# A change to a kernel

A Trainium2 kernel in raw Bass. Each change is traced through the code before it is run; then its result is given, and at the end why.

## The inputs

From the reference program:

~~~python
D_MODEL = 2048
BATCH = 1
SEQ = 1024
DEPTH = 1
D_MIX = D_MODEL
D_HGRN = D_MIX // 2
D_GLA = D_MIX - D_HGRN
HGRN_DK = 128
HGRN_HEADS = D_HGRN // HGRN_DK
HGRN_DV = D_HGRN // HGRN_HEADS
GLA_HEADS = 4
GLA_DK_TOTAL = D_GLA // 2
GLA_DK = GLA_DK_TOTAL // GLA_HEADS
GLA_DV = D_GLA // GLA_HEADS
GLA_GATE_RANK = 16
GLA_GATE_TAU = 16.0
PLE_DIM = 256
CHUNK = 64
EPS = 1e-6
IN_SPLITS = [D_HGRN, D_HGRN, D_HGRN, D_HGRN,
             GLA_DK_TOTAL, GLA_DK_TOTAL, D_GLA, D_GLA,
             GLA_GATE_RANK]
D_IN = sum(IN_SPLITS)
kernel_name = "hgrn2_gla_parallel_heads_ple"
_drawn_inputs = setup_inputs
def setup_inputs(seed: int = 0) -> dict:
    key = jax.random.key(seed)
    ks = jax.random.split(key, 16)
    f32 = jnp.float32
    nrm = lambda k, shape, s: (jax.random.normal(k, shape, f32) * s)
    gain = lambda k, shape: 1.0 + 0.02 * jax.random.normal(k, shape, f32)
    return {
        "x": jax.random.normal(ks[0], (BATCH, SEQ, D_MODEL), f32),
        "p": jax.random.normal(ks[1], (DEPTH, BATCH, SEQ, PLE_DIM), f32),
        "norm_mix_w": gain(ks[2], (DEPTH, D_MODEL)),
        "w_in": nrm(ks[3], (DEPTH, D_MODEL, D_IN), D_MODEL ** -0.5),
        "hgrn_lb": nrm(ks[4], (DEPTH + 1, D_HGRN), 0.1),
        "gla_gate_w2": nrm(ks[5], (DEPTH, GLA_GATE_RANK, GLA_DK_TOTAL), GLA_GATE_RANK ** -0.5),
        "gla_gate_b": nrm(ks[6], (DEPTH, GLA_DK_TOTAL), 0.01),
        "hgrn_norm_w": gain(ks[7], (DEPTH, D_HGRN)),
        "gla_norm_w": gain(ks[8], (DEPTH, D_GLA)),
        "w_out": nrm(ks[9], (DEPTH, D_MIX, D_MODEL), D_MIX ** -0.5),
        "ple_proj": nrm(ks[10], (DEPTH, PLE_DIM, D_MODEL), PLE_DIM ** -0.5),
        "ple_norm_w": gain(ks[11], (DEPTH, D_MODEL)),
        "ple_gate_norm_w": gain(ks[12], (DEPTH, D_MODEL)),
        "ple_gate_w": nrm(ks[13], (DEPTH, D_MODEL, D_MODEL), D_MODEL ** -0.5),
        "ple_gate_b": nrm(ks[14], (DEPTH, D_MODEL), 0.01),
        "final_norm_w": gain(ks[15], (D_MODEL,)),
    }
def setup_inputs(seed=0):
    import zlib
    import numpy as np
    out = dict(_drawn_inputs(seed))
    spreads = {}
    factors = {'norm_mix_w': 3.28,
     'hgrn_lb': 8.0,
     'gla_gate_b': 30.002,
     'hgrn_norm_w': 86.989,
     'gla_norm_w': 91.462,
     'ple_norm_w': 200.0,
     'ple_gate_norm_w': 64.0,
     'ple_gate_b': 200.0,
     'final_norm_w': 20.712}
    for name, (base, spread) in spreads.items():
        noise = np.random.default_rng([zlib.crc32(name.encode()), seed]).standard_normal(out[name].shape)
        drawn = base * np.exp(spread * noise) if base else spread * noise
        out[name] = __import__('jax').numpy.asarray(drawn.astype(out[name].dtype))
    for name, factor in factors.items():
        out[name] = (out[name] * factor).astype(out[name].dtype)
    return out
~~~

## The kernel

This version passes the check below. Parts that the changes do not touch are left out, as marked.

~~~python
from contextlib import ExitStack
import numpy as np
import concourse.bass as bass
from concourse import mybir
F32 = mybir.dt.float32
F32R = mybir.dt.float32r
U8 = mybir.dt.uint8
ALU = mybir.AluOpType
ACT = mybir.ActivationFunctionType
AX = mybir.AxisListType
P = 128
SEQ, D = 1024, 2048
KT = D // P
HALVES = 2
TH = SEQ // HALVES
C = 128
NC_ = TH // C
LEVELS = 7
NH, NG = 8, 4
HEADS = NH + NG
PLE = 256
# ... lines 22 to 27 left out
SLABS_H, SLABS_G = 4, 6
I_SLABS = NH * SLABS_H + NG * SLABS_G
E_SLABS, E_TILES = 2, KT
O_SLAB = I_SLABS + E_SLABS
G_SLAB = O_SLAB + KT
SLABS = G_SLAB + KT
E_TILE = I_SLABS
O_TILE = E_TILE + E_TILES
# ... lines 36 to 38 left out
SIGS = 3 * HEADS + KT
# ... lines 40 to 53 left out
class Steps:
# ... lines 55 to 65 left out
    def fresh(self):
        self.space()
        if self.n:
            self.eng.wait_ge(self.sem, self.n)
            self.eng.sem_clear(self.sem)
            self.n = 0
def build(nc, x, p, slabs, w_glr, w2, vec, lb_rows, masks, restart, ident_d, out, e_scratch):
    with ExitStack() as ctx:
# ... lines 74 to 77 left out
        act_hi = sb("act_hi", [P, KT, TH], F32R)
        act_lo = sb("act_lo", [P, KT, TH], F32R)
# ... lines 80 to 84 left out
        def unit(i, n=1):
            v = work[:, i:i + n, :]
            return v.rearrange("p n t -> p (n t)")
        v_feat = unit(0, 2)
        q_t, k_t, b_t = unit(2), unit(3), unit(4)
        qb, kt = unit(5), unit(6)
        junk = unit(5, 2)
        kt_pos = unit(7)
        v_pos = unit(8, 2)
# ... lines 94 to 99 stand in the diff
        mask_f32 = work[:, 17:21, :].rearrange("p n t -> p (n t)")[:, 0:LEVELS * TH // 2]
        glr_raw = work[:, 17:21, :].rearrange("p n t -> p (n t)")[:, 4 * TH - KT * RANK:]
        x_in = work[:, 0:16, :].rearrange("p (t a) n -> p t (a n)", t=4)
        glr_pos = x_lv[0]
        p_raw = unit(10, 2)
# ... lines 105 to 111 left out
        sq_sum = sb("sq_sum", [P, TH])
# ... lines 113 to 119 left out
        ident = sb("ident", [P, P])
        ones = sb("ones", [P, P])
        glr_w = sb("glr_w", [P, KT, 2 * RANK], F32R)
        state_h = sb("state_h", [P, NH * P])
        state_g = sb("state_g", [P, NG * 2 * P])
# ... lines 125 to 142 left out
        acc = [bank("acc0"), bank("acc1")]
        lv_ps = [bank("lv0"), bank("lv1")]
        so_ps = [bank("so0"), bank("so1")]
        tr_ps, ms_ps = bank("tr"), bank("ms")
# ... lines 147 to 160 left out
        acc_ready = sem("acc_ready")
        acc_free = [sem("acc_free0"), sem("acc_free1")]
# ... lines 163 to 169 left out
        qk_ready, dgps_ready, dg_ready = sem("qk_ready"), sem("dgps_ready"), sem("dg_ready")
        kttr_ready, ktpos_ready = sem("kttr_ready"), sem("ktpos_ready")
# ... lines 172 to 174 left out
        o_ready, o_copied, oss_ready = sem("o_ready"), sem("o_copied"), sem("oss_ready")
        ovar_ready, oy0_ready, on_ready = sem("ovar_ready"), sem("oy0_ready"), sem("on_ready")
        ontr_ready, y_ready = sem("ontr_ready"), sem("y_ready")
        p_loaded, ptr_ready, pT_hi, pT_lo = sem("p_loaded"), sem("ptr_ready"), sem("pT_hi"), sem("pT_lo")
        e_sq, e_added = sem("e_sq"), sem("e_added")
# ... lines 180 to 182 left out
        rows_ready, rvar_ready, ry0_ready = sem("rows_ready"), sem("rvar_ready"), sem("ry0_ready")
# ... lines 184 to 191 left out
        def tile_done(h, o):
            return h * TILES + (o + 3)
        def tile_free(h, half_no):
            return h * (TILES // 2) + (half_no + 2)
# ... lines 196 to 271 left out
        def _(pool):
# ... lines 273 to 283 left out
            for h in range(HALVES):
# ... lines 285 to 288 left out
                for k in range(KT - 2):
                    nc.gpsimd.tensor_copy(act_hi[:, k, :], feat[:, k, :]).then_inc(act_hi_ready, 1)
# ... lines 291 to 293 left out
        def _(pe):
# ... lines 295 to 298 left out
            def slab(h, s, par, half_no, hooks=None, act_from=None, last_use=False):
                hooks = hooks or {}
                pe.wait_ge(acc_free[par], h * (TILES // 2) + (half_no + 1))
                g = h * SLABS + s
                for k in range(KT):
                    if k % 8 == 0:
                        pe.wait_ge(w_hi_ready, g * 2 + (k // 8 + 1))
                        pe.wait_ge(w_lo_ready, g * 2 + (k // 8 + 3))
                    if act_from is not None:
                        pe.wait_ge(act_hi_ready, h * (3 * KT) + (act_from + k + 1))
                        pe.wait_ge(act_lo_ready, h * (3 * KT) + (act_from + k + 1))
                    cols = slice((k % 8) * P, (k % 8 + 1) * P)
                    last = passes(acc[par][:, :], w_hi[par][:, k // 8, cols], w_lo[par][:, k // 8, cols],
                                  act_hi[:, k, :], act_lo[:, k, :], k == 0, k == KT - 1)
                    if k == KT - 1:
                        last.then_inc(acc_ready, 1)
                    elif last_use and k % 4 == 3:
                        last.then_inc(act_free, 1)
                    if k in hooks:
                        hooks[k]()
            def v_transpose(R, nb, h, half_no):
                pe.wait_ge(glrt_ready, h + 1)
                pe.wait_ge(acc_free[nb - 1], tile_free(h, half_no))
                pe.wait_ge(y_ready, R + 1)
                for vb in range(nb):
                    for c in range(NC_):
                        last = nc.tensor.transpose((tr_ps, ms_ps)[vb][:, c * P:(c + 1) * P],
                                                   v_feat[:, vb * TH + c * C:vb * TH + (c + 1) * C], ident[:, :])
                last.then_inc(vtr_ready, 1)
            def k_transpose(R):
                pe.wait_ge(kt_ready, R + 1)
                pe.wait_ge(v_ready, R + 1)
                for c in range(NC_):
                    last = nc.tensor.transpose(tr_ps[:, c * P:(c + 1) * P], kt[:, c * C:(c + 1) * C], ident[:, :])
# ... lines 333 to 339 stand in the diff
                return so_ps[(c * nb) // NC_][:, (c * nb) % NC_ * P:((c * nb) % NC_ + nb) * P]
            def state_update(R, nb):
                pe.wait_ge(ktpos_ready, R + 1)
                pe.wait_ge(o_copied, R + 1)
                for c in range(NC_):
                    last = nc.tensor.matmul(so_view(nb, c), kt_pos[:, c * P:(c + 1) * P],
                                            v_pos[:, c * nb * P:(c + 1) * nb * P], start=True, stop=True)
                last.then_inc(su_ready, 1)
            def level(R, l):
                pe.wait_ge(lv_in, R * LEVELS + (l + 1))
                pe.wait_ge(masked, R * LEVELS + (l + 1))
                s = 1 << l
                for c in range(NC_):
                    xc = x_lv[l % 2][:, c * C:(c + 1) * C]
                    upper = xc.rearrange("p (n two s) -> p n two s", two=2, s=s)[:, :, 1, :]
                    last = nc.tensor.matmul(lv_ps[l % 2][:, c * 64:(c + 1) * 64].rearrange("p (n s) -> p n s", s=s),
                                            xc, upper, start=True, stop=True)
                last.then_inc(lv_ready, 1)
            def readout(R, nb):
                pe.wait_ge(masked, R * LEVELS + (LEVELS + 2))
                pe.wait_ge(s_ready, R + 1)
                pe.wait_ge(qb_ready, R + 1)
                for c in range(NC_):
                    nc.tensor.matmul(so_view(nb, c), attn[:, c * C:(c + 1) * C],
                                     v_pos[:, c * nb * P:(c + 1) * nb * P], start=True, stop=False)
                    last = nc.tensor.matmul(so_view(nb, c), qb[:, c * C:(c + 1) * C],
                                            s_in[:, c * nb * P:(c + 1) * nb * P], start=False, stop=True)
                last.then_inc(o_ready, 1)
            def o_transpose(R, nb, logit_no=None):
                pe.wait_ge(on_ready, R + 1)
                if logit_no is not None:
                    pe.wait_ge(ls_ready, logit_no)
                for vb in range(nb):
                    for c in range(NC_):
                        last = nc.tensor.transpose((tr_ps, ms_ps)[vb][:, c * P:(c + 1) * P],
                                                   on_pos[:, (c * nb + vb) * P:(c * nb + vb + 1) * P], ident[:, :])
                last.then_inc(ontr_ready, 1)
            def gate_logits(R, m):
                pe.wait_ge(dg_ready, R)
# ... lines 379 to 381 left out
            def levels(R, ls):
                return {k: (lambda l=l: level(R, l)) for k, l in ls}
            def hgrn_iteration(h, n, rec, first_hooks=None):
                r0 = h * HEADS + n
                hooks = first_hooks or [{}, {}, {}, {}]
                if rec:
                    R = r0 - 1
                    hooks[0] = {7: lambda: k_transpose(R), 15: lambda: state_update(R, 1)}
                    hooks[1] = levels(R, ((2, 0), (6, 1), (10, 2), (14, 3)))
                    hooks[2] = levels(R, ((2, 4), (6, 5), (10, 6)))
                    hooks[3] = {1: lambda: readout(R, 1), 11: lambda: o_transpose(R, 1)}
                hooks[3][15] = lambda: v_transpose(r0, 1, h, n * 2)
# ... lines 394 to 411 stand in the diff
            def transpose_x(h, k):
                if k >= len(ring):
                    pe.wait_ge(act_lo_ready, h * (3 * KT) + (k - len(ring) + 1))
                    pe.wait_ge(act_hi_ready, h * (3 * KT) + (k - len(ring) + 1))
                elif k == 0:
                    pe.wait_ge(xn_ready, h * 4 + 4)
                for t in range(4):
                    last = nc.tensor.transpose(ring[k % len(ring)][:, t * P:(t + 1) * P],
                                               x_in[:, t, k * P:(k + 1) * P], ident[:, :])
                last.then_inc(xt_ready, 1)
            def row_sums(h):
                pe.wait_ge(g2_ready, h * KT + KT)
                for t in range(4):
                    last = nc.tensor.matmul(ms_ps[:, t:t + 1], sq_sum[:, t * P:(t + 1) * P], ones[:, 0:1],
                                            start=True, stop=True)
                last.then_inc(fsum_ready, 1)
            def transpose_out(h, n):
# ... lines 429 to 431 left out
                for j in range(4):
                    last = nc.tensor.transpose(ring[n % 4][:, j * P:(j + 1) * P],
                                               feat[:, 4 * g + j, t * P:(t + 1) * P], ident[:, :])
                last.then_inc(ft_ready, 1)
            def glr_product(h):
# ... lines 437 to 439 left out
                for t in range(4):
                    cols = slice(t * 2 * RANK, (t + 1) * 2 * RANK)
                    for k in range(KT):
                        nc.tensor.matmul(ms_ps[:, cols], act_lo[:, k, t * P:(t + 1) * P], glr_w[:, k, :],
                                         start=(k == 0), stop=False)
                        last = nc.tensor.matmul(ms_ps[:, cols], act_hi[:, k, t * P:(t + 1) * P], glr_w[:, k, :],
                                                start=False, stop=(k == KT - 1))
                last.then_inc(glr_ready, 1)
            def glr_transpose(h):
                pe.wait_ge(glrpos_ready, h + 1)
                for t in range(4):
                    last = nc.tensor.transpose(tr_ps[:, t * P:(t + 1) * P], glr_pos[:, t * P:(t + 1) * P], ident[:, :])
                last.then_inc(glrtr_ready, 1)
            for k in range(len(ring)):
                transpose_x(0, k)
            for h in range(HALVES):
                hooks = [{k: (lambda k=k: transpose_x(h, k + len(ring))) for k in range(KT - len(ring))},
                         {15: lambda: glr_product(h)}, {}, {9: lambda: glr_transpose(h)}]
                if h:
                    hooks[1][2] = lambda: row_sums(h - 1)
                    for n, (j, k) in enumerate([(1, k) for k in (8, 10, 12, 14)]
                                               + [(2, k) for k in (4, 5, 7, 8, 10, 11, 13, 14)]
                                               + [(3, k) for k in (1, 3, 5, 7)]):
                        hooks[j][k] = lambda n=n: transpose_out(h - 1, n)
                hgrn_iteration(h, 0, False, hooks)
# ... lines 465 to 486 stand in the diff
                        pe.wait_ge(w_hi_ready, (h * SLABS + s) * 2 + 2)
                        pe.wait_ge(w_lo_ready, (h * SLABS + s) * 2 + 4)
                    pe.wait_ge(acc_free[par], h * (TILES // 2) + (o // 2 + 1))
                    cols = slice((e % 8) * P, (e % 8 + 1) * P)
                    for k in range(2):
                        last = passes(acc[par][:, :], w_hi[s % 2][:, k, cols], w_lo[s % 2][:, k, cols],
                                      act_hi[:, KT - 2 + k, :], act_lo[:, KT - 2 + k, :], k == 0, k == 1)
# ... lines 494 to 503 stand in the diff
                        def x_transpose(c=c, par=par):
                            pe.wait_ge(xb_loaded[par], (h * 8 + i) * 16 + 16)
                            pe.wait_ge(xt_copied, h * KT + (c + 1))
                            if first and par == 1:
                                pe.wait_ge(rvar_ready, h * 2 + 1)
                            for t in range(4):
# ... lines 510 to 516 stand in the diff
                    o_pair(i)
                o_pair(KT // 2 - 1, last=True)
                def g_pair(i, first=False, last=False):
                    for par in range(2):
                        hooks = {}
                        if first and par == 0:
                            def h_rows():
                                pe.wait_ge(h_added, h * KT + KT)
                                pe.wait_ge(xt_copied, h * KT + (KT + 2))
                                nc.tensor.matmul(ms_ps[:, :], ones[:, :], sq_sum[:, :], start=True,
                                                 stop=True).then_inc(rows_ready, 1)
                            hooks = {11: h_rows}
                        if last and par == 1 and h < HALVES - 1:
                            hooks = {k + 10: (lambda k=k: transpose_x(h + 1, k)) for k in range(len(ring))}
# ... lines 531 to 540 left out
        def _(act):
# ... lines 542 to 544 left out
            def split_weights(h, s, par, prev_tile):
                act.wait_ge(acc_ready, h * TILES + (prev_tile + 3))
                g = h * SLABS + s
                for j in range(2):
                    act.wait_ge(raw_loaded[j], g * 16 + 16)
                    nc.scalar.copy(w_hi[par][:, j, :], w_raw[j][:, :]).then_inc(w_hi_ready, 1)
            def softplus(h, no, src, ready_sem, ready_val, bias=None):
                act.wait_ge(ready_sem, ready_val)
                act.wait_ge(ls_ready, h * SIGS + (no + 1))
# ... lines 554 to 561 left out
            def rec_decays(R):
                act.wait_ge(kt_arg, R + 1)
                A(kt, kt, ACT.Exp).then_inc(kt_exp, 1)
                A(qb, b_t, ACT.Exp).then_inc(qb_exp, 1)
                A(e_last, b_t[:, C - 1:TH:C], ACT.Exp).then_inc(elast_ready, 1)
            def rec_level(R, l):
                act.wait_ge(lv_arg, R * LEVELS + (l + 1))
                A(x_lv[l % 2], x_lv[l % 2], ACT.Exp).then_inc(lv_exp, 1)
            def k_copy(R):
                act.wait_ge(kttr_ready, R + 1)
                nc.scalar.copy(kt_pos, tr_ps[:, :]).then_inc(ktpos_ready, 1)
                act.wait_ge(dgps_ready, R + 1)
                nc.scalar.copy(diag, ms_ps[:, 0:NC_]).then_inc(dg_ready, 1)
# ... lines 575 to 577 left out
            def v_copy(R, nb):
                act.wait_ge(vtr_ready, R + 1)
                v = v_pos[:, 0:NC_ * nb * P].rearrange("p (c b n) -> p c b n", b=nb, n=P)
                for vb in range(nb):
                    ins = nc.scalar.copy(v[:, :, vb, :], (tr_ps, ms_ps)[vb][:, :].rearrange("p (c n) -> p c n", n=P))
                    ins.then_inc(v_ready, 1) if vb == nb - 1 else st.mark(ins)
            def o_squares(R, nb):
                act.wait_ge(o_copied, R + 2)
# ... lines 586 to 593 left out
            def f_gate(h, n):
                softplus(h, n * 3, acc[1][:, :], acc_ready, tile_done(h, n * SLABS_H + 1))
                sigmoid(h, n * 3)
                act.wait_ge(f_ready, h * NH + (n + 1))
                A(t2, t2, ACT.Ln).then_inc(g_ready, 1)
            def hgrn_iteration(h, n):
                r0 = h * HEADS + n
# ... lines 601 to 616 left out
                split_weights(h, s + 3, 1, s + 1)
                rec_level(R, 6)
                f_gate(h, n)
                split_weights(h, s + 4, 0, s + 2)
                o_squares(R, 1)
# ... lines 622 to 628 stand in the diff
                sg = m * 3 + 3 * NH
                rec_decays(R)
                split_weights(h, s + 1, 1, s - 1)
                rec_level(R, 0)
                softplus(h, sg - 1, acc[1][:, :], acc_ready, tile_done(h, s - 1))
                sigmoid(h, sg - 1)
                k_copy(R)
                rec_level(R, 1)
                split_weights(h, s + 2, 0, s)
                v_copy_feat(h, s, 0, 0)
                for l in (2, 3, 4):
                    rec_level(R, l)
                split_weights(h, s + 3, 1, s + 1)
                rec_level(R, 5)
                v_copy_feat(h, s + 1, 1, 1)
                rec_level(R, 6)
                split_weights(h, s + 4, 0, s + 2)
                act.wait_ge(hv_ready, r0 + 1)
# ... lines 647 to 656 stand in the diff
                ins = A(ms_ps[:, :], work[:, bass.ds(c, 1), :].rearrange("p o n -> p (o n)"), ACT.Square,
                        accum_out=x_ss[:, bass.ds(c, 1)])
                ins.then_inc(xss_ready, 1) if last else st.mark(ins)
            def x_rsqrt(h):
                act.wait_ge(xvar_ready, h + 1)
# ... lines 662 to 664 left out
            def wait_act_free(h, stage_no, k):
                if k % 4 == 0:
                    if k < 12:
                        act.wait_ge(act_free, h * 6 + stage_no * 3 + (k // 4 + 1))
                    else:
                        act.wait_ge(acc_ready, tile_done(h, (G_TILE, TILES)[stage_no] - 1))
# ... lines 671 to 694 left out
            for h in range(HALVES):
                for k in range(KT):
# ... lines 697 to 699 left out
                    A(act_hi[:, k, :], ring[k % 5][:, :], ACT.Copy, scale=nmix[:, k:k + 1]).then_inc(act_hi_ready, 1)
# ... lines 701 to 709 left out
                nc.scalar.copy(glr_pos.rearrange("p (t n) -> p t n", t=4)[:, :, 0:2 * RANK],
                               ms_ps[:, 0:8 * RANK].rearrange("p (t n) -> p t n", t=4)).then_inc(glrpos_ready, 1)
# ... lines 712 to 717 left out
                nc.scalar.copy(glr_t[0:2 * RANK, :], tr_ps[0:2 * RANK, :]).then_inc(glrt_ready, 1)
                v_copy(h * HEADS, 1)
                st.fresh()
                with act.Fori(1, NH) as n:
                    hgrn_iteration(h, n)
# ... lines 723 to 744 stand in the diff
                        split_weights(h, O_SLAB, 0, E_TILE + 7)
                    act.wait_ge(acc_ready, tile_done(h, E_TILE + e))
                    if e >= 2:
                        act.wait_ge(e_stored[par], h * 128 + 16 * (e // 2))
                        act.wait_ge(e_added, h * E_TILES + (e - 1))
                    elif e == 0:
                        act.wait_ge(acc_free[1], tile_free(h, (I_SLABS - 1) // 2))
                    A((t1, t2)[par], acc[par][:, :], ACT.Square).then_inc(e_sq, 1)
# ... lines 753 to 759 stand in the diff
                act.wait_ge(acc_ready, tile_done(h, O_TILE - 1))
                act.wait_ge(act_hi_ready, h * (3 * KT) + (2 * KT - 2))
                for k in range(KT - 2, KT):
                    nc.scalar.copy(act_hi[:, k, :], feat[:, k, :]).then_inc(act_hi_ready, 1)
                rv = h * 2 + 1
# ... lines 765 to 769 left out
                def o_tile(i, par):
                    c = i * 2 + par
                    act.wait_ge(xbt_ready, h * KT + (c + 1))
                    nc.scalar.copy(xt_sb[par], (tr_ps, ms_ps)[par][:, :]).then_inc(xt_copied, 1)
                def h_square(i, par):
                    act.wait_ge(acc_free[par], tile_free(h, i + O_TILE // 2))
# ... lines 776 to 778 left out
                def split_h(k):
                    wait_act_free(h, 0, k)
                    act.wait_ge(h1_ready, h * KT + min(k + 1, KT))
                    A(act_hi[:, k, :], feat[:, k, :], ACT.Copy, scale=pgn[:, k:k + 1]).then_inc(act_hi_ready, 1)
# ... lines 783 to 835 left out
        def _(vec_e):
# ... lines 837 to 846 left out
            def log_sigmoid(h, no, src):
                vec_e.wait_ge(sp_ready, h * SIGS + (no + 1))
                st.wait()
                v.scalar_tensor_tensor(out=t2, in0=src, scalar=0.0, in1=t1, op0=ALU.min, op1=ALU.subtract
                                       ).then_inc(ls_ready, 1)
            def silu(h, sig_no, dst, src, scale, par):
                vec_e.wait_ge(sig_ready, h * SIGMOIDS + (sig_no + 1))
                v.scalar_tensor_tensor(out=dst, in0=src, scalar=scale, in1=t2, op0=ALU.mult, op1=ALU.mult
                                       ).then_inc(acc_free[par], 1)
            def rec_begin(R):
                b3 = b_t.rearrange("p (c n) -> p c n", n=C)
# ... lines 858 to 864 stand in the diff
            def level_arg(R, l):
                s = 1 << l
                blo, bup = halves_of(b_t, l)
                xlo, xup = halves_of(x_lv[l % 2], l)
                mid = blo[:, :, s - 1:s].to_broadcast([P, TH // (2 * s), s])
                st.mark(v.tensor_tensor(xlo, mid, blo, ALU.subtract))
                v.tensor_tensor(xup, bup, mid, ALU.subtract).then_inc(lv_arg, 1)
            def level_mul(R, l):
                vec_e.wait_ge(lv_exp, R * LEVELS + (l + 1))
                xlo, xup = halves_of(x_lv[l % 2], l)
                klo, _ = halves_of(k_t, l)
                _, qup = halves_of(q_t, l)
                st.mark(v.tensor_tensor(xlo, xlo, klo, ALU.mult))
                v.tensor_tensor(xup, xup, qup, ALU.mult).then_inc(lv_in, 1)
            def mask_level(R, l):
                vec_e.wait_ge(lv_ready, R * LEVELS + (l + 1))
                s = 1 << l
                st.space()
                st.wait()
                v.copy_predicated(halves_of(attn, l)[1], mask_sb[:, l, :].rearrange("p (n s) -> p n s", s=s),
                                  lv_ps[l % 2][:, 0:TH // 2].rearrange("p (n s) -> p n s", s=s)
                                  ).then_inc(masked, 1)
            def decayed(R):
                vec_e.wait_ge(kt_exp, R + 1)
                v.tensor_tensor(kt, kt, k_t, ALU.mult).then_inc(kt_ready, 1)
                vec_e.wait_ge(qb_exp, R + 1)
                v.tensor_tensor(qb, qb, q_t, ALU.mult).then_inc(qb_ready, 1)
            def state_chain(R, nb, state):
                w = nb * P
                st.mark(v.tensor_copy(s_in[:, 0:w], state))
                vec_e.wait_ge(su_ready, R + 1)
                vec_e.wait_ge(elast_ready, R + 1)
                for c in range(NC_):
                    st.wait()
                    dst = s_in[:, (c + 1) * w:(c + 2) * w] if c < NC_ - 1 else state
                    ps = so_ps[(c * nb) // NC_][:, (c * nb) % NC_ * P:((c * nb) % NC_ + nb) * P]
                    ins = v.scalar_tensor_tensor(out=dst, in0=s_in[:, c * w:(c + 1) * w], scalar=e_last[:, c:c + 1],
                                                 in1=ps, op0=ALU.mult, op1=ALU.add)
                    st.mark(ins) if c < NC_ - 1 else ins.then_inc(s_ready, 1)
            def o_copy(R, nb):
                w = nb * P
                vec_e.wait_ge(o_ready, R + 1)
                vec_e.wait_ge(dg_ready, R + 1)
# ... lines 908 to 960 left out
            def q_gate(h, n):
                log_sigmoid(h, n * 3 + 1, acc[0][:, :])
                silu(h, n * 3 + 1, q_t, acc[0][:, :], SCALE, 0)
                vec_e.wait_ge(acc_free[0], tile_free(h, n * 2 + 1))
            def g_first(h, i, par):
# ... lines 966 to 968 left out
                vec_e.wait_ge(acc_ready, tile_done(h, c + G_TILE))
                v.tensor_tensor(g_t, acc[par][:, :], r_h[:, :], ALU.mult).then_inc(acc_free[par], 1)
                vec_e.wait_ge(acc_free[par], tile_free(h, i + G_TILE // 2))
                v.tensor_scalar(g_t, g_t, gv[:, 0:1], None, ALU.add).then_inc(g_arg, 1)
            def g_rest(h, i, par):
# ... lines 974 to 976 left out
                v.scalar_tensor_tensor(out=g_m, in0=e_in[par], scalar=gv[:, 1:2], in1=r_e[:, :],
                                       op0=ALU.mult, op1=ALU.mult).then_inc(e_used, 1)
                vec_e.wait_ge(e_used, h * KT + (c + 1))
                log_sigmoid(h, c + 3 * HEADS, g_t)
                vec_e.wait_ge(sig_ready, h * SIGMOIDS + (c + (3 * NH + 2 * NG + 1)))
# ... lines 982 to 989 left out
                v.tensor_tensor(sq_sum[:, :], sq_sum[:, :], t1, ALU.add).then_inc(g2_ready, 1)
                vec_e.wait_ge(g2_ready, h * KT + (c + 1))
            def f_factors(h):
                vec_e.wait_ge(fsum_ready, h + 1)
                v.tensor_scalar(f_var, ms_ps[:, 0:4], 1.0 / D, EPS, ALU.mult, ALU.add).then_inc(fvar_ready, 1)
# ... lines 995 to 997 left out
            def f_scale(h, ns):
                for n in ns:
                    vec_e.wait_ge(ft_ready, h * 16 + (n + 1))
                    vec_e.wait_ge(out_stored[n % 4], h * 64 + (16 * (n // 4) + 16))
                    v.tensor_scalar(stage[n % 4], ring[n % 4][:, :], f_r[:, n // 4:n // 4 + 1], None, ALU.mult
                                    ).then_inc(ft_copied, 1)
            def rec_first(h, R, z_no, z_sig, z_dst):
                decayed(R)
                level_arg(R, 0)
# ... lines 1007 to 1013 stand in the diff
                mask_level(R, l)
                level_arg(R, l + 2)
                level_mul(R, l + 2)
            def hgrn_iteration(h, n):
                r0 = h * HEADS + n
# ... lines 1019 to 1024 left out
                vec_e.wait_ge(hv_ready, r0 + 1)
                f_gate(h, n)
                mask_level(R, LEVELS - 2)
                decay_sum(h, n)
                mask_level(R, LEVELS - 1)
                o_copy(R, 1)
                o_norm(R, 1)
# ... lines 1032 to 1038 stand in the diff
                s, sg, sig = m * SLABS_G + NH * SLABS_H, m * 3 + 3 * NH, m * 2 + 3 * NH
                head_constants(r0, m + NH, m)
                zb = rec_nb - 1
                rec_first(h, R, sg - 1, sig - 1, zs[:, zb * TH:(zb + 1) * TH])
                state_chain(R, rec_nb, state_h[:, (NH - 1) * P:NH * P] if rec_nb == 1
# ... lines 1044 to 1046 left out
                vec_e.wait_ge(lv_in, R * LEVELS + LEVELS)
                vec_e.wait_ge(acc_ready, tile_done(h, s + 2))
                v.tensor_copy(k_t, acc[0][:, :]).then_inc(acc_free[0], 1)
                for l in (LEVELS - 2, LEVELS - 1):
                    mask_level(R, l)
                vec_e.wait_ge(hv_ready, r0 + 1)
                vec_e.wait_ge(sp_ready, h * SIGS + (sg + 1))
# ... lines 1054 to 1056 left out
                vec_e.wait_ge(ls_ready, h * SIGS + (sg + 2))
                st.mark(v.tensor_tensor_scan(b_t, restart_sb[:, :], t2, 0.0, ALU.mult, ALU.add))
                st.wait()
                st.mark(v.tensor_scalar(b_t, b_t, 1.0 / TAU, None, ALU.mult))
                vec_e.wait_ge(acc_ready, tile_done(h, s + 3))
# ... lines 1062 to 1073 stand in the diff
            x_factors(0)
            for t in range(4):
                x_scale(t)
            vec_e.wait_ge(const_loaded, 16 * 6)
            st.mark(v.tensor_copy(mask_sb[:, :, :],
# ... lines 1079 to 1098 left out
            for h in range(HALVES):
# ... lines 1100 to 1114 left out
                vec_e.wait_ge(hv_ready, h * HEADS + 1)
# ... lines 1116 to 1124 left out
                        vec_e.wait_ge(s, h * 64 + 16)
                rec_begin(h * HEADS)
                st.fresh()
                with vec_e.Fori(1, NH) as n:
                    hgrn_iteration(h, n)
# ... lines 1130 to 1151 stand in the diff
                        vec_e.wait_ge(e_added, h * E_TILES + e)
# ... lines 1153 to 1172 stand in the diff
                def row_factors(no, dst):
                    vec_e.wait_ge(rows_ready, no)
                    v.tensor_scalar(t1, ms_ps[:, :], 1.0 / D, EPS, ALU.mult, ALU.add).then_inc(rvar_ready, 1)
                    st.mark(v.memset(sq_sum[:, :], 0.0))
                    vec_e.wait_ge(ry0_ready, no)
# ... lines 1178 to 1181 left out
                def h_tile(i, par):
                    c = i * 2 + par
                    vec_e.wait_ge(acc_ready, tile_done(h, c + O_TILE))
                    vec_e.wait_ge(xt_copied, h * KT + (c + 3))
                    v.tensor_tensor(h_sb[par], acc[par][:, :], xt_sb[par], ALU.add).then_inc(acc_free[par], 1)
                    vec_e.wait_ge(acc_free[par], tile_free(h, i + O_TILE // 2))
# ... lines 1188 to 1190 left out
                    v.tensor_tensor(sq_sum[:, :], sq_sum[:, :], (t1, t2)[par], ALU.add).then_inc(h_added, 1)
# ... lines 1192 to 1279 left out
~~~

## The check

Each version is built for the chip and then run in the instruction-level simulator with its race detector on. The run must end, and the outputs must be finite and agree with the reference within bounds. A version can fail by a data race, a semaphore race, a deadlock, NaN or inf, wrong values, a read of memory that it has not written, or a refusal by the build. The simulator fills memory that was never written with NaN and refuses most reads of bytes that still belong to an earlier tile.

## Change 1, to the kernel above

~~~diff
--- before.py
+++ after.py
@@ -94,6 +94,7 @@
         on_pos = unit(10, 2)
         zs = unit(12, 2)
         s_in = unit(14, 2)
+        qk = unit(21)
         attn = unit(16)
         t1, t2 = unit(17), unit(18)
         x_lv = [unit(19), unit(20)]
@@ -333,7 +334,7 @@
                 last.then_inc(kttr_ready, 1)
                 pe.wait_ge(qk_ready, R + 1)
                 for c in range(NC_):
-                    last = nc.tensor.matmul(ms_ps[:, c:c + 1], x_lv[1][:, c * C:(c + 1) * C], ones[:, 0:1],
+                    last = nc.tensor.matmul(ms_ps[:, c:c + 1], qk[:, c * C:(c + 1) * C], ones[:, 0:1],
                                             start=True, stop=True)
                 last.then_inc(dgps_ready, 1)
             def so_view(nb, c):
@@ -394,18 +395,38 @@
                 for j in range(SLABS_H):
                     slab(h, n * SLABS_H + j, j % 2, n * 2 + j // 2, hooks[j],
                          0 if (not rec and j == 0) else None)
-            def gla_iteration(h, m, rec_nb):
+            def gla_iteration(h, m, rec_nb, last=False):
                 r0 = h * HEADS + (m + NH)
                 R = r0 - 1
                 hooks = [{7: lambda: k_transpose(R), 15: lambda: state_update(R, rec_nb)},
                          levels(R, ((2, 0), (6, 1), (10, 2), (14, 3))),
                          levels(R, ((2, 4), (6, 5), (10, 6))),
                          {1: lambda: gate_logits(r0, m), 7: lambda: readout(R, rec_nb)},
-                         {13: lambda: o_transpose(R, rec_nb, (h * SIGS + (m * 3 + (3 * NH + 2))))},
-                         {11: lambda: v_transpose(r0, 2, h, m * 3 + NH * SLABS_H // 2)}]
+                         {13: lambda: o_transpose(R, rec_nb, (h * SIGS + (m * 3 + (3 * NH + 2))))}, {}]
+                def own_v():
+                    v_transpose(r0, 2, h, m * 3 + NH * SLABS_H // 2)
+                if last:
+                    hooks[4][11] = hooks[4].pop(13)
+                    hooks[4].update(levels(r0, ((14, 0),)))
+                    hooks[4][15] = own_v
+                    hooks[5] = levels(r0, ((1, 1), (6, 2), (11, 3), (15, 4)))
+                    hooks[5][3] = lambda: k_transpose(r0)
+                    hooks[5][9] = lambda: state_update(r0, 2)
+                    hooks[5][13] = lambda: transpose_p(h, r0)
+                else:
+                    hooks[5][11] = own_v
                 for j in range(SLABS_G):
                     slab(h, m * SLABS_G + (NH * SLABS_H + j), j % 2,
                          m * 3 + (NH * SLABS_H // 2 + j // 2), hooks[j])
+            def transpose_p(h, R):
+                pe.wait_ge(p_loaded, h * 16 + 16)
+                pe.wait_ge(ktpos_ready, R + 1)
+                pe.wait_ge(dg_ready, R + 1)
+                for k in range(2):
+                    for t in range(4):
+                        last = nc.tensor.transpose((tr_ps, ms_ps)[k][:, t * P:(t + 1) * P],
+                                                   p_raw[:, t * PLE + k * P:t * PLE + (k + 1) * P], ident[:, :])
+                    last.then_inc(ptr_ready, 1)
             pe.wait_ge(const_loaded, 16 * 6)
             pe.wait_ge(const_ready, 1)
             ring = [lv_ps[0], lv_ps[1], so_ps[0], so_ps[1], tr_ps]
@@ -465,22 +486,13 @@
                 with pe.Fori(1, NH) as n:
                     hgrn_iteration(h, n, True)
                 gla_iteration(h, 0, 1)
-                with pe.Fori(1, NG) as m:
+                with pe.Fori(1, NG - 1) as m:
                     gla_iteration(h, m, 2)
+                gla_iteration(h, NG - 1, 2, last=True)
                 R = h * HEADS + (HEADS - 1)
-                pe.wait_ge(p_loaded, h * 16 + 16)
-                pe.wait_ge(o_copied, R + 1)
-                for k in range(2):
-                    for t in range(4):
-                        last = nc.tensor.transpose(so_ps[k][:, t * P:(t + 1) * P],
-                                                   p_raw[:, t * PLE + k * P:t * PLE + (k + 1) * P], ident[:, :])
-                    last.then_inc(ptr_ready, 1)
-                k_transpose(R)
                 pe.wait_ge(pT_hi, h * 2 + 2)
                 pe.wait_ge(pT_lo, h * 2 + 2)
-                hooks = {e: (lambda l=l: level(R, l)) for e, l in ((1, 0), (3, 1), (4, 2), (6, 3), (7, 4), (9, 5), (10, 6))}
-                hooks[2] = lambda: state_update(R, 2)
-                hooks[12] = lambda: readout(R, 2)
+                hooks = {2: lambda: level(R, 5), 5: lambda: level(R, 6), 8: lambda: readout(R, 2)}
                 for e in range(E_TILES):
                     s, par, o = I_SLABS + e // 8, e % 2, E_TILE + e
                     if e % 8 == 0:
@@ -494,10 +506,10 @@
                     last.then_inc(acc_ready, 1)
                     if e in hooks:
                         hooks[e]()
-                o_transpose(R, 2)
-                pe.wait_ge(y_ready, h * HEADS + (HEADS + 1))
-                pe.wait_ge(e_added, h * E_TILES + E_TILES)
-                nc.tensor.matmul(ms_ps[:, :], ones[:, :], sq_sum[:, :], start=True, stop=True).then_inc(rows_ready, 1)
+                def e_rows():
+                    pe.wait_ge(y_ready, h * HEADS + (HEADS + 1))
+                    pe.wait_ge(e_added, h * E_TILES + E_TILES)
+                    nc.tensor.matmul(ms_ps[:, :], ones[:, :], sq_sum[:, :], start=True, stop=True).then_inc(rows_ready, 1)
                 def o_pair(i, first=False, last=False):
                     for par in range(2):
                         c = i * 2 + par
@@ -510,7 +522,11 @@
                                 ins = nc.tensor.transpose((tr_ps, ms_ps)[par][:, t * P:(t + 1) * P],
                                                           x_blk[par][:, t * P:(t + 1) * P], ident[:, :])
                             ins.then_inc(xbt_ready, 1)
-                        slab(h, c + O_SLAB, par, i + O_TILE // 2, {9: x_transpose},
+                        hooks = {9: x_transpose}
+                        if first and par == 0:
+                            hooks[1] = lambda: o_transpose(R, 2)
+                            hooks[8] = e_rows
+                        slab(h, c + O_SLAB, par, i + O_TILE // 2, hooks,
                              KT if (first and par == 0) else None, last and par == 1)
                 o_pair(0, True)
                 with pe.Fori(1, KT // 2 - 1) as i:
@@ -622,7 +638,7 @@
                 softplus(h, sg + 1, acc[0][:, :], acc_ready, tile_done(h, s + 2))
                 sigmoid(h, sg + 1)
                 v_copy(r0, 1)
-            def gla_iteration(h, m, rec_nb):
+            def gla_iteration(h, m, rec_nb, last=False):
                 r0 = h * HEADS + (m + NH)
                 R = r0 - 1
                 s = m * SLABS_G + NH * SLABS_H
@@ -647,10 +663,20 @@
                 softplus(h, sg, ms_ps[:, :], logit_ready, h * NG + (m + 1), bias=hv_now[:, 0:1])
                 split_weights(h, s + 5, 1, s + 3)
                 o_squares(R, rec_nb)
+                if last:
+                    rec_decays(r0)
+                    rec_level(r0, 0)
+                    rec_level(r0, 1)
+                    v_copy(r0, 2)
                 split_weights(h, s + 6, 0, s + 4)
                 softplus(h, sg + 1, acc[0][:, :], acc_ready, tile_done(h, s + 4))
                 sigmoid(h, sg + 1)
-                v_copy(r0, 2)
+                if last:
+                    k_copy(r0)
+                    for l in (2, 3, 4):
+                        rec_level(r0, l)
+                else:
+                    v_copy(r0, 2)
             ring = [lv_ps[0], lv_ps[1], so_ps[0], so_ps[1], tr_ps]
             def x_square(c, last):
                 st.wait()
@@ -723,22 +749,21 @@
                     st.fresh()
                 gla_iteration(h, 0, 1)
                 st.fresh()
-                with act.Fori(1, NG) as m:
+                with act.Fori(1, NG - 1) as m:
                     gla_iteration(h, m, 2)
                     st.fresh()
+                gla_iteration(h, NG - 1, 2, last=True)
+                st.fresh()
                 R = h * HEADS + (HEADS - 1)
                 sg = 3 * HEADS - 1
                 for k in range(2):
                     act.wait_ge(ptr_ready, h * 2 + (k + 1))
-                    nc.scalar.copy(act_hi[:, KT - 2 + k, :], so_ps[k][:, :]).then_inc(pT_hi, 1)
-                rec_decays(R)
-                rec_level(R, 0)
-                split_weights(h, I_SLABS + 1, 1, I_SLABS - 1)
+                    act.wait_ge(acc_ready, tile_done(h, I_SLABS - 1))
+                    nc.scalar.copy(act_hi[:, KT - 2 + k, :], (tr_ps, ms_ps)[k][:, :]).then_inc(pT_hi, 1)
                 softplus(h, sg, acc[1][:, :], acc_ready, tile_done(h, I_SLABS - 1))
                 sigmoid(h, sg)
-                k_copy(R)
-                rec_level(R, 1)
-                after = {1: 2, 3: 3, 4: 4, 6: 5, 7: 6}
+                split_weights(h, I_SLABS + 1, 1, I_SLABS - 1)
+                after = {0: 5, 2: 6}
                 for e in range(E_TILES):
                     par = e % 2
                     if e == 8:
@@ -753,7 +778,7 @@
                     nc.scalar.copy(e_buf[par], acc[par][:, :]).then_inc(acc_free[par], 1)
                     if e in after:
                         rec_level(R, after[e])
-                    if e == 13:
+                    if e == 11:
                         o_squares(R, 2)
                 st.fresh()
                 act.wait_ge(y_ready, h * HEADS + (HEADS + 1))
@@ -858,7 +883,7 @@
                 st.wait()
                 v.tensor_tensor(kt.rearrange("p (c n) -> p c n", n=C), b3[:, :, C - 1:C].to_broadcast([P, NC_, C]),
                                 b3, ALU.subtract).then_inc(kt_arg, 1)
-                v.tensor_tensor(x_lv[1], q_t, k_t, ALU.mult).then_inc(qk_ready, 1)
+                v.tensor_tensor(qk, q_t, k_t, ALU.mult).then_inc(qk_ready, 1)
             def halves_of(t, l):
                 b4 = t.rearrange("p (n two s) -> p n two s", two=2, s=1 << l)
                 return b4[:, :, 0, :], b4[:, :, 1, :]
@@ -1007,7 +1032,6 @@
                 level_mul(R, 0)
                 log_sigmoid(h, z_no, acc[1][:, :])
                 silu(h, z_sig, z_dst, acc[1][:, :], 1.0, 1)
-                vec_e.wait_ge(dgps_ready, R + 1)
                 level_arg(R, 1)
                 level_mul(R, 1)
             def next_level(R, l):
@@ -1032,7 +1056,7 @@
                 q_gate(h, n)
                 y_out(R, 1, n - 1, 2)
                 rec_begin(r0)
-            def gla_iteration(h, m, rec_nb):
+            def gla_iteration(h, m, rec_nb, last=False):
                 r0 = h * HEADS + (m + NH)
                 R = r0 - 1
                 half = NH * SLABS_H // 2 + m * 3 if isinstance(m, int) else m * 3 + NH * SLABS_H // 2
@@ -1062,12 +1086,26 @@
                 v.tensor_scalar(q_t, acc[1][:, :], SCALE, None, ALU.mult).then_inc(acc_free[1], 1)
                 o_copy(R, rec_nb)
                 o_norm(R, rec_nb)
+                if last:
+                    vec_e.wait_ge(acc_free[1], tile_free(h, half + 1))
+                    rec_begin(r0)
+                    decayed(r0)
+                    level_arg(r0, 0)
+                    level_mul(r0, 0)
+                    level_arg(r0, 1)
+                    level_mul(r0, 1)
                 y_out(R, rec_nb, NH - 1 if rec_nb == 1 else (m - 1) * 2 + NH, 2 if rec_nb == 1 else 1)
                 log_sigmoid(h, sg + 1, acc[0][:, :])
                 vec_e.wait_ge(y_ready, R + 2)
                 silu(h, sig, zs[:, 0:TH], acc[0][:, :], 1.0, 0)
                 vec_e.wait_ge(acc_free[0], tile_free(h, half + 2))
-                rec_begin(r0)
+                if last:
+                    next_level(r0, 0)
+                    state_chain(r0, 2, state_g[:, m * 2 * P:(m + 1) * 2 * P])
+                    next_level(r0, 1)
+                    next_level(r0, 2)
+                else:
+                    rec_begin(r0)
             st.mark(v.memset(state_h[:, :], 0.0))
             st.mark(v.memset(state_g[:, :], 0.0))
             v.memset(ones[:, :], 1.0).then_inc(const_ready, 1)
@@ -1130,22 +1168,26 @@
                     st.fresh()
                 gla_iteration(h, 0, 1)
                 st.fresh()
-                with vec_e.Fori(1, NG) as m:
+                with vec_e.Fori(1, NG - 1) as m:
                     gla_iteration(h, m, 2)
                     st.fresh()
+                gla_iteration(h, NG - 1, 2, last=True)
                 R = h * HEADS + (HEADS - 1)
                 st.mark(v.tensor_copy(hv_rec[:, 0:3], hv_now[:, 0:3]))
                 for k in range(2):
                     vec_e.wait_ge(pT_hi, h * 2 + (k + 1))
-                    v.tensor_tensor(act_lo[:, KT - 2 + k, :], so_ps[k][:, :],
+                    v.tensor_tensor(act_lo[:, KT - 2 + k, :], (tr_ps, ms_ps)[k][:, :],
                                     act_hi[:, KT - 2 + k, :].bitcast(F32), ALU.subtract).then_inc(pT_lo, 1)
-                rec_first(h, R, 3 * HEADS - 1, 3 * NH + 2 * NG - 1, zs[:, TH:2 * TH])
+                next_level(R, 3)
+                log_sigmoid(h, 3 * HEADS - 1, acc[1][:, :])
+                silu(h, 3 * NH + 2 * NG - 1, zs[:, TH:2 * TH], acc[1][:, :], 1.0, 1)
                 def y_low(k):
                     vec_e.wait_ge(act_hi_ready, h * (3 * KT) + (KT + k + 1))
                     v.tensor_tensor(act_lo[:, k, :], feat[:, k, :], act_hi[:, k, :].bitcast(F32), ALU.subtract
                                     ).then_inc(act_lo_ready, 1)
                 st.mark(v.memset(sq_sum[:, :], 0.0))
-                after = {1: 0, 3: 1, 4: 2, 6: 3, 7: 4}
+                y_low_after = {3: range(0, 2), 4: range(2, 4), 6: range(4, 6), 7: range(6, 8), 8: range(8, 10),
+                               12: range(10, 12), 13: range(12, 14)}
                 for e in range(E_TILES):
                     vec_e.wait_ge(e_sq, h * E_TILES + (e + 1))
                     if e:
@@ -1153,20 +1195,16 @@
                     else:
                         st.wait()
                     v.tensor_tensor(sq_sum[:, :], sq_sum[:, :], (t1, t2)[e % 2], ALU.add).then_inc(e_added, 1)
-                    if e == 2:
-                        state_chain(R, 2, state_g[:, (NG - 1) * 2 * P:NG * 2 * P])
-                    if e in after:
-                        next_level(R, after[e])
-                    if e in (9, 10):
-                        mask_level(R, e - 4)
-                    if e == 13:
+                    if e == 0:
+                        next_level(R, 4)
+                    if e in (2, 5):
+                        mask_level(R, LEVELS - 2 + (e == 5))
+                    if e == 10:
                         o_copy(R, 2)
+                    if e == 11:
                         o_norm(R, 2)
-                    if e in (5, 8, 11, 12):
-                        for k in range((5, 8, 11, 12).index(e) * 3, (5, 8, 11, 12).index(e) * 3 + 3):
-                            y_low(k)
-                for k in range(12, KT - 2):
-                    y_low(k)
+                    for k in y_low_after.get(e, ()):
+                        y_low(k)
                 y_out(R, 2, 2 * (NG - 1) + NH, 1)
                 for k in range(KT - 2, KT):
                     y_low(k)
~~~

### Trace

1. Hunks in order.
 - Buffers: `qk = unit(21)` is a new view of `work`.
 - PE `k_transpose`: the diagonal sums read `qk`, not `x_lv[1]`, into `ms_ps[:, c:c+1]`.
 - PE `gla_iteration(last)`: `o_transpose` moves from k=13 to k=11 of slab 4. Level 0 and `own_v` are at k=14 and 15. Slab 5 carries levels 1–4, `k_transpose`, `state_update` and `transpose_p` for r0.
 - PE `transpose_p`: into `tr_ps`/`ms_ps`, not `so_ps`.
 - PE main: the loop ends at NG-1, then a last call. E hooks keep level 5 (e=2), level 6 (e=5) and readout (e=8). `e_rows` and `o_transpose` become hooks of the first O slab.
 - ACT `gla_iteration(last)`: `rec_decays`, levels 0, 1, `v_copy`, later `k_copy` and levels 2–4.
 - ACT main: the p copies wait for tile I_SLABS-1, then the last softplus/sigmoid, then `after = {0: 5, 2: 6}`; `o_squares` at e=11.
 - DVE: `rec_begin` writes `qk`; `rec_first` drops the `dgps_ready` wait; the last iteration does `rec_begin` to level 4.
 - DVE main: p low parts, `next_level(R, 3)`, then `log_sigmoid` and `silu`; the E loop is rescheduled.

2. `qk`. Writer: `v.tensor_tensor(qk, q_t, k_t, ALU.mult).then_inc(qk_ready, 1)`. Reader: `pe.wait_ge(qk_ready, R + 1)` and then the matmul. For the next overwrite, `o_copy(R)` has waited `dg_ready, R + 1`, whose copy follows `dgps_ready`. The dropped `dgps_ready` wait protected `x_lv[1]`, which the diagonal sums no longer read, so its removal closes. The size of `work` and the users of unit 21 are left out, so its fit is not established.

3. The last iteration, h=0, m=3: r0=11, R=10, s=3*6+32=50, half=16+9=25. DVE `rec_begin(11)` stands after `o_norm(10)` and after `acc_free[1] >= tile_free(0, 26)` = 28. That count is one initial grant plus pairs 0..26, the last from the `q_t` copy of slab 53. It closes. `junk` covers `qb`/`kt`, and ACT issues `o_squares(R, rec_nb)` before `rec_decays(r0)`. The `o_norm` body is left out, so its wait on the squares cannot be quoted.

4. Levels 0 and 1 ahead of `y_out(10)`: can PE and DVE block each other? `o_transpose` at slab 4, k=11 needs `on_ready` 11, issued by DVE before `rec_begin`. DVE then needs ACT's `kt_exp`, `qb_exp` and `lv_exp` 78, 79 (11*7+1, +2). ACT issues those after `o_squares`, before `v_copy`. PE level 0 at k=14 waits `lv_in` 78 and `masked` 78. Readout's LEVELS+2 shows that `masked` starts two ahead, so 78 means level 5 of R=10 is masked. `own_v` at k=15 waits `y_ready` 12, which DVE gives after `y_out`. No cycle.

5. Slab 5. Level 1 (k=1), then `k_transpose(11)` waits `v_ready` 12, from the ACT `v_copy` that only needs slab 4's k=15 hook. ACT goes on to `split_weights(s+6, 0, s+4)`, softplus and sigmoid of sg+1, then `k_copy`. DVE meets it: `log_sigmoid(sg+1)`, `silu`, `next_level(r0, 0)`. The level-2 exp comes on ACT after `k_copy`, which needs only PE's k=3 hook. `state_chain` needs `su_ready` 12, from PE k=9 behind level 2 at k=6. Levels 3 and 4 follow in matching order: ACT `for l in (2, 3, 4): rec_level(r0, l)`, DVE `next_level(r0, 1)`, `next_level(r0, 2)`. It closes; at the end `lv_exp` stands at 11*7+5 = 82.

6. `transpose_p` at k=13: it waits `ktpos_ready` 12 and `dg_ready` 12, so `tr_ps` and the diagonal columns of `ms_ps` are copied out first. `p_raw` shares units 10–11 with `on_pos`; the load's own waits are left out. ACT waits for slab 55 before overwriting `act_hi` rows 14 and 15: `act.wait_ge(acc_ready, tile_done(h, I_SLABS - 1))`. DVE waits `pT_hi` before `act_lo`. Both close.

7. The E prologue, in queue order, h=0, R=11.
 - DVE after the two p subtractions: `next_level(R, 3)`, then `log_sigmoid(h, 3 * HEADS - 1, acc[1][:, :])`, then `silu(..., acc[1][:, :], 1.0, 1)`.
 - `next_level(R, 3)` is `mask_level(R, 3)`, `level_arg(R, 5)`, `level_mul(R, 5)`.
 - `mask_level` gets `lv_ready` 81 from PE slab 5, k=11. `level_arg(5)` raises `lv_arg` to 83.
 - `level_mul(R, 5)` begins `vec_e.wait_ge(lv_exp, R * LEVELS + (l + 1))`, which is 77+6 = 83. `lv_exp` is 82.

8. Does ACT reach the sixth exp? The printed increment is in `rec_level`: `.then_inc(lv_exp, 1)`. For l=5 it is called by `if e in after: rec_level(R, after[e])` with `after = {0: 5, 2: 6}`, at the end of the e=0 trip. Before it, that trip executes `elif e == 0: act.wait_ge(acc_free[1], tile_free(h, (I_SLABS - 1) // 2))`. I_SLABS = 8*4+4*6 = 56, so 55//2 = 27 and the value is 29.

9. Who brings `acc_free[1]` to 29? One initial grant plus pairs 0..27; pair 27, parity 1 is slab 55, the second z slab. Its release is the DVE `silu` with par 1: `.then_inc(acc_free[par], 1)`. Could another consumer of `acc[1]` supply it? In `gla_iteration` the parity-1 releases of m=3 are for slabs 51 (`v_copy_feat`) and 53 (`q_t`), pairs 25 and 26. The e=1 copy releases pair 28, but is later on ACT. So only that `silu` makes 29, and it stands behind `level_mul(R, 5)` on DVE.

10. The cycle: DVE waits `lv_exp` 83; ACT issues it only after `acc_free[1]` 29; DVE issues that only after the `lv_exp` wait. Could the wait pass without the cycle through an early lv_exp surplus? Each head calls levels 0..6 once and the waits use R*7+l+1 without an offset, so a surplus would let `level_mul` read before the exp. None is printed. An earlier block is also likely: the ACT sigmoid uses the `t2` that the same late `log_sigmoid` writes (`silu` multiplies by `t2` after `sig_ready`); its body is left out, but the `acc_free[1]` wait alone suffices.

11. Was the old pairing free of this? Old `rec_first` placed `log_sigmoid` and `silu` before `level_arg(R, 1)`, with the level-1 exp on ACT ahead of the E loop and level 2 after e=1 on both engines. The reordering is what closes the loop.

12. Remaining places, had it run on. `next_level(R, 4)` at DVE e=0 needs the level-6 exp after ACT e=2. ACT e=2 needs `e_added` 1, incremented before `next_level`, so that pairing closes. PE hook e=2 (level 5) and e=5 (level 6) fit the masks at DVE e=2 and e=5. `o_copy` at e=10 follows readout at PE e=8. `e_rows` at the first O slab, k=8 waits `y_ready` 13, given by DVE `y_out(R, 2, ...)`, which needs `o_transpose` at k=1; no cycle there.

13. Ranking. The DVE–ACT cycle of step 10 is met on every schedule in the first half, before the E tiles. Behind it as unproven possibilities stand the size of `work` for unit 21 and the p load's waits. The forecast is a hang: DVE stuck on `lv_exp` 83 and ACT short of it, with PE running out of released banks soon after.

Verdict before the run: it deadlocks (chance of passing: 4 in 100).

### Result

The version deadlocked.

~~~text
DeadlockException: Deadlock detected!
simulate(): machine quiescent with 33 timeline(s) still parked — deadlock:
  core 0 I-10712: parked on SemWait { wait: SyncWait { sync_type: semaphore, id: 156, ant_name: Some("lv_exp"), wait_mode: sem_ge_imm, wait_value: Some(83), wait_reg: None }, receive_overhead_ns: 7 }
  core 0 I-119: parked on SemWait { wait: SyncWait { sync_type: semaphore, id: 131, ant_name: Some("acc_free0"), wait_mode: sem_ge_imm, wait_value: Some(30), wait_reg: None }, receive_overhead_ns: 0 }
  core 0 I-3058: parked on SemWait { wait: SyncWait { sync_type: semaphore, id: 132, ant_name: Some("acc_free1"), wait_mode: sem_ge_imm, wait_value: Some(29), wait_reg: None }, receive_overhead_ns: 29 }
[cut]
~~~

## Trying a fix

Step 10 found it: DVE `I-10712` waits `lv_exp` 83, the sixth exp of R=11. The `acc_free1` 29 release stands behind it in `silu`; the wait on `acc_free0` 30 needs E tile 0's copy. The cut message names no engines. `silu` must precede `next_level(R, 3)`.

~~~diff
--- before.py
+++ after.py
@@ -1179,7 +1179,7 @@
                     v.tensor_tensor(act_lo[:, KT - 2 + k, :], (tr_ps, ms_ps)[k][:, :],
                                     act_hi[:, KT - 2 + k, :].bitcast(F32), ALU.subtract).then_inc(pT_lo, 1)
-                next_level(R, 3)
                 log_sigmoid(h, 3 * HEADS - 1, acc[1][:, :])
                 silu(h, 3 * NH + 2 * NG - 1, zs[:, TH:2 * TH], acc[1][:, :], 1.0, 1)
+                next_level(R, 3)
                 def y_low(k):
                     vec_e.wait_ge(act_hi_ready, h * (3 * KT) + (KT + k + 1))
~~~

`silu` now brings `acc_free[1]` to 29 without the sixth exp. ACT can finish E tile 0 and issue that exp once `level_arg(R, 5)` has raised `lv_arg` to 83. No count or space total changes. The E-loop schedule, the first O slab and the second half have not run yet; a hidden race in the left-out bodies of `o_copy`, `o_norm` or the loads is the main risk. A pass is likelier than not. Chance of passing: 72 in 100.

The patched version passed the check.

The pass confirms that running slab 55's `log_sigmoid` and `silu` before DVE's wait for the sixth exp ends the deadlock; it does not separate the two releases. No chip ran the patched version. The patch cures the fault and gives up only running `next_level(R, 3)` ahead of the z gate. "`silu` must precede" is too strong: moving the call `rec_level(R, 5)` on ACT ahead of `softplus` would also break the cycle. The forecast's remaining risk rested on left-out bodies; the run found no fault there.

## Why change 1 failed

The deciding rule is from the code: a cycle of in-order semaphore waits never ends. In the original kernel `rec_first` ran `silu` before `level_arg(R, 1)`, and up to that `silu` it needed, of the recurrence's exps, only those for `kt`, `qb` and level 0, which ACT issued before its softplus. A chip would hang too (not run there).

The trace in hindsight. The forecast of a hang was right, and steps 7 to 10 decided it.

Step 10's guess of an earlier block in the sigmoid remains likely but unproven, since that body is left out. The parked wait on `acc_free1` 29 does not settle it: PE waits for the same count before E tile 1 (57 // 2 + 1 = 29), and the message names no engine. Steps 3, 6 and 9 also leaned on left-out bodies or waits (`o_norm`, the p load, `v_copy_feat`). The doubts of step 13, unit 21 of `work` and the p load, are settled for the simulator: the patched version keeps both unchanged and passes. Step 12's places, which the failing run did not get through, passed with it.

To carry over. When a step that waits is moved ahead of an operation that other engines wait for, such as the release of an accumulator bank, check that no semaphore the moved step waits for is issued, directly or through further engines, only after a wait for that operation.
